# A change to a kernel

A Trainium2 kernel in Tile. Each change is traced through the code before it is run; then its result is given, and at the end why.

## The inputs

From the reference program:

~~~python
D_MODEL = 1024
BATCH = 1
SEQ = 512
DEPTH = 1
GRID_W = 64
HEAD_DIM = 64
NA_HEADS = 8
NA_KH_MAX = 8
NA_KW = 16
NA_QBLK = 16
NA_BAND = 2 * NA_KW
NA_W = NA_HEADS * HEAD_DIM
GQA_HEADS = 8
GQA_KV_HEADS = 2
GQA_QBLK = 128
ROPE_THETA = 10000.0
GQA_Q_W = GQA_HEADS * HEAD_DIM
GQA_KV_W = GQA_KV_HEADS * HEAD_DIM
MEM_TOKENS = 256
MEM_HEADS = 4
MEM_HEAD_DIM = 128
MEM_W = MEM_HEADS * MEM_HEAD_DIM
N_BRANCH = 3
BRANCH_WIDTH = 512
GATE_W = N_BRANCH * D_MODEL
IN_W = 3 * NA_W + GQA_Q_W + 2 * GQA_KV_W + MEM_W + GATE_W
N_EXPERTS = 16
EC_CAPACITY_FACTOR = 2
D_FF_EXPERT = 1024
LN_EPS = 1e-5
RMS_EPS = 1e-6
DN_ALPHA = (2 * DEPTH) ** 0.25
DN_BETA = (8 * DEPTH) ** -0.25
NEG_INF = -1e30
kernel_name = "hybrid_natten_gqa_mem_ec_moe_deepnorm"
_drawn_inputs = setup_inputs
def setup_inputs(seed: int = 0) -> dict:
    key = jax.random.key(seed)
    ks = jax.random.split(key, 20)
    def nrm(k, shape, scale):
        return jax.random.normal(k, shape, jnp.float32) * scale
    return {
        "x": nrm(ks[0], (BATCH, SEQ, D_MODEL), 1.0),
        "mem": nrm(ks[1], (BATCH, MEM_TOKENS, D_MODEL), 1.0),
        "w_in": nrm(ks[2], (DEPTH, D_MODEL, IN_W), D_MODEL ** -0.5),
        "b_gate": nrm(ks[3], (DEPTH, GATE_W), 0.1),
        "na_rpb": nrm(ks[4], (DEPTH, NA_HEADS, 2 * NA_KH_MAX - 1, 2 * NA_KW - 1), 0.05),
        "gqa_q_gain": 1.0 + nrm(ks[5], (DEPTH, HEAD_DIM), 0.1),
        "gqa_k_gain": 1.0 + nrm(ks[6], (DEPTH, HEAD_DIM), 0.1),
        "w_mem_kv": nrm(ks[7], (DEPTH, D_MODEL, 2 * MEM_W), D_MODEL ** -0.5),
        "w_branch": nrm(ks[8], (DEPTH, N_BRANCH, BRANCH_WIDTH, D_MODEL), BRANCH_WIDTH ** -0.5),
        "w_out": nrm(ks[9], (DEPTH, D_MODEL, D_MODEL), D_MODEL ** -0.5 * DN_BETA),
        "ln1_g": 1.0 + nrm(ks[10], (DEPTH, D_MODEL), 0.1),
        "ln1_b": nrm(ks[11], (DEPTH, D_MODEL), 0.02),
        "w_router": nrm(ks[12], (DEPTH, D_MODEL, N_EXPERTS), D_MODEL ** -0.5),
        "w_gate_up": nrm(ks[13], (DEPTH, N_EXPERTS, D_MODEL, 2 * D_FF_EXPERT), D_MODEL ** -0.5),
        "w_down": nrm(ks[14], (DEPTH, N_EXPERTS, D_FF_EXPERT, D_MODEL), D_FF_EXPERT ** -0.5 * DN_BETA),
        "ln2_g": 1.0 + nrm(ks[15], (DEPTH, D_MODEL), 0.1),
        "ln2_b": nrm(ks[16], (DEPTH, D_MODEL), 0.02),
    }
def setup_inputs(seed=0):
    import zlib
    import numpy as np
    out = dict(_drawn_inputs(seed))
    spreads = {}
    factors = {'b_gate': 8.0,
     'na_rpb': 26.693,
     'gqa_q_gain': 8.0,
     'gqa_k_gain': 8.0,
     'ln1_b': 2.799,
     'ln2_b': 2.869}
    for name, (base, spread) in spreads.items():
        noise = np.random.default_rng([zlib.crc32(name.encode()), seed]).standard_normal(out[name].shape)
        drawn = base * np.exp(spread * noise) if base else spread * noise
        out[name] = __import__('jax').numpy.asarray(drawn.astype(out[name].dtype))
    for name, factor in factors.items():
        out[name] = (out[name] * factor).astype(out[name].dtype)
    return out
~~~

## The kernel

This version passes the check below. Parts that the changes do not touch are left out, as marked.

~~~python
import math
from contextlib import ExitStack
import concourse.bass as bass
import concourse.tile as tile
from concourse import mybir
from concourse.masks import make_identity
from concourse._compat import with_exitstack
F32 = mybir.dt.float32
F32R = mybir.dt.float32r
F16 = mybir.dt.float16
I32 = mybir.dt.int32
AF = mybir.ActivationFunctionType
ALU = mybir.AluOpType
AX = mybir.AxisListType
PSUM = bass.MemoryType.PSUM
P = 128
D = 1024
S = 512
KD = 8
NT = 4
NEXP = 16
CAP = 64
DN_ALPHA = 2.0 ** 0.25
LN_EPS = 1e-5
RMS_EPS = 1e-6
NEG = -1e30
RSQRT_SEED = float(0x5F3759DF)
RSQRT_SEED_NEG = float(0x5F3759DF - (1 << 30) - (1 << 22))
N_UNITS = 74
RING = ("E0", "A2", "A3", "A0", "A1", "B0", "B1", "A8", "P", "PT", "A4", "raw", "G0a", "G0b", "G1a", "N", "X", "lo", "A7", "G1b", "Ma",
        "Mb", "VS", "bf")
ONCE = ("G1a", "G1b", "lo")
LEAVE = {"VS": 9, "bf": 9, "Mb": 11}
LAST_ROWS = "Mb"
PAIRED = {"X": ("lo2", "hi3"), "N": ("hiB", "hm")}
N_EARLY = 12
HOMES = {30: "E0", 31: "A5", 32: "A6", 33: "bf", N_UNITS - 1: "A7"}
X_SCALE = 1024.0
A_SCALE = 16384.0
@with_exitstack
def layer_kernel(ctx: ExitStack, tc: tile.TileContext, xt, xn, first0, wu, bgate, rpb, gains, wrt,
                 lnp, lnt, wgu, wdn, csn, nmask, tri, iota, out, dbg=None):
    nc = tc.nc
    dbg = dbg or {}
    def dump(name, ap):
        if name in dbg:
            nc.sync.dma_start(dbg[name], ap)
    cp = ctx.enter_context(tc.tile_pool(name="cp", bufs=1))
    rp = ctx.enter_context(tc.tile_pool(name="rp", bufs=1))
    sp = ctx.enter_context(tc.tile_pool(name="sp", bufs=4))
    ps = ctx.enter_context(tc.tile_pool(name="ps", bufs=1, space=PSUM))
    ctx.enter_context(tc.manual_schedule())
    def R(tag, shape, name, dt=F32, bufs=None):
        return rp.tile(shape, dt, name=name, tag=tag, bufs=bufs)
    PS_BUFS = {"mm": 3, "S0": 1, "S1": 1, "T0": 1, "T1": 1, "Y": 1}
    class Halves:
        def __init__(self, a, b):
            self.t = (a, b)
        def __getitem__(self, ix):
            k = ix[1]
            if isinstance(k, slice):
                h = k.start // 4
                k = slice(k.start - 4 * h, k.stop - 4 * h)
            else:
                h, k = divmod(k, 4)
            return self.t[h][(ix[0], k) + tuple(ix[2:])]
    def RH(tag, name, dt=F32R):
        return Halves(*(R(tag + c, [P, 4, S], name + c, dt) for c in "ab"))
    turn = {"S": 0, "T": 0}
    def PB(tag, name, shape=(P, 512), ix=None):
        if tag in turn:
            if ix is None:
                ix = turn[tag]
                turn[tag] = 1 - ix
            tag += str(ix)
        return ps.tile(list(shape), F32, name=name, tag=tag, bufs=PS_BUFS[tag])
    def small(shape, name, dt=F32, bufs=2):
        return sp.tile(shape, dt, name=name, tag=name, bufs=bufs)
    def hi_lo(hi, lo, src):
        nc.scalar.copy(hi, src)
        nc.vector.tensor_tensor(lo, src, hi.bitcast(F32), op=ALU.subtract)
    def rsqrt(y, v, hv, a):
        rsqrt_seed(y, v, hv)
        rsqrt_steps(y, hv, a)
    def rsqrt_seed(y, v, hv):
        nc.vector.tensor_scalar(y.bitcast(I32), v.bitcast(I32), -0.5, RSQRT_SEED, op0=ALU.mult, op1=ALU.add)
        nc.vector.tensor_scalar(hv, v, -0.5, None, op0=ALU.mult)
    def rsqrt_steps(y, hv, a):
        for _ in range(3):
            nc.vector.tensor_tensor(a, y, y, op=ALU.mult)
            nc.vector.tensor_tensor(a, a, hv, op=ALU.mult)
            nc.vector.scalar_tensor_tensor(y, a, 1.5, y, op0=ALU.add, op1=ALU.mult)
    def rsqrt_col(var, scale):
        v, hv, y, a = (small([P, 1], n) for n in ("rq_v", "rq_h", "rq_y", "rq_a"))
        nc.gpsimd.tensor_scalar(v, var, scale, LN_EPS, op0=ALU.mult, op1=ALU.add)
        nc.gpsimd.tensor_scalar(hv, v, -0.5, None, op0=ALU.mult)
        nc.gpsimd.tensor_scalar(y.bitcast(I32), v.bitcast(I32), -0.5, RSQRT_SEED, op0=ALU.mult, op1=ALU.add)
        for _ in range(3):
            nc.gpsimd.tensor_scalar(a, y, hv, y, op0=ALU.mult, op1=ALU.mult)
            nc.gpsimd.tensor_scalar(y, a, 1.5, y, op0=ALU.add, op1=ALU.mult)
        return y
    twins = {}
    def twin(tag, dt=F32):
        if tag not in twins:
            twins[tag] = [R(tag, [P, 2, 1024], f"{tag}_twin", dt), 0]
        t = twins[tag]
        t[1] += 1
        return t[0][:, (t[1] - 1) % 2]
    def hi_tile(i):
        return R(("hi", "hiB", "hi3")[i % 3], [P, 1024], f"whi{i}", F32R)
    class Stream:
        AHEAD_DMA = 2
        def __init__(self):
            self.nd = 0
            self.ns = 0
            self.used = 0
            self.raw = {}
            self.hl = {}
        def _dma(self):
            i = self.nd
            if 2 <= i < 10:
                if i % 2 == 0:
                    self.wide = R(("A7", "A8", "B0", "B1")[i // 2 - 1], [P, 2, 1024], f"raw{i}")
                t = self.wide[:, i % 2]
            else:
                t = twin("raw")
# ... lines 127 to 131 left out
        def _split(self):
# ... lines 133 to 136 left out
            if i in HOMES:
                both = R(HOMES[i], [P, 2, 1024], f"whl{i}", F32R)
# ... lines 139 to 145 left out
        def prefetch(self, n=2):
            while self.ns < min(N_UNITS, self.used + n):
                self._split()
            while self.nd < min(N_UNITS, self.ns + self.AHEAD_DMA):
# ... lines 150 to 156 left out
    def lo_tile(i):
        if i % 3 == 2:
            return R("lo2", [P, 1024], f"wlo{i}", F32R)
        return twin("lo", F32R)
    after = {}
    ws = Stream()
    fr = [R(t, [P, 2, 768], f"first{j}") for j, t in enumerate(("A2", "Ma"))]
    fh = [R(t, [P, 2, 768], f"firsth{j}", F32R) for j, t in enumerate(("A3", "E0"))]
# ... lines 165 to 195 left out
    warm = PB("Y", "warm")
# ... lines 197 to 246 left out
    ST = {}
    def g_mem():
        ST["A5"] = R("A5", [P, 2, 1024], "mkzs")
        ST["A6"] = R("A6", [P, 2, 1024], "mvzs")
        mk = R("bf", [P, 2, 4, 256], "mkT", F32R)
        mv = ST["A6"][:, 0].rearrange("p (m f) -> p m f", m=2)
        qm = [R(t, [P, 4, S], f"qmT{t}", F32R) for t in ("A2", "Ma")]
        ST.update(mkT=mk, mv=mv, qmT=qm)
# ... lines 255 to 356 left out
    def g_gqa():
        kk = R("A7", [P, 4, S], "kk", F32R)
        b1t = R("B1", [P, 2, 1024], "vgt")
        vg = b1t[:, 0, :512].rearrange("p (m f) -> p m f", m=NT)
        ST.update(khh=kk[:, 0:2], klo=kk[:, 2:4], vg=vg, qs=(R("A4", [P, 4, S], "qs0", F32R), R("A8", [P, 4, S], "qs1", F32R)),
                  rope=(R("VS", [P, 1024], "ropesq"), b1t[:, 1]), zr=R("B0", [P, 2, 1024], "ropeout"))
        for q in range(3):
            us = ws.take(2)
            zs = ST["A5" if q % 2 else "A6"][:, 1, :512 if q == 0 else 1024].rearrange("p (m c) -> p m c", m=NT)
# ... lines 366 to 432 left out
                    nc.gpsimd.tensor_tensor(macc[:, j], macc[:, j], tmp, op=ALU.add)
            if pre:
                yield from pre(jp)
    def g_na_qk(hp):
        if hp == 0:
            ST["nqk"] = R("A0", [P, 4, S], "nqk", F32R)
            ST["nklo"] = R("A1", [P, 2, S], "nklo", F32R)
        st, klo = ST["nqk"], ST["nklo"]
        for i in range(2):
            u, = ws.take()
            ws.prefetch()
            acc = PB("mm", f"nqk{hp}{i}")
            t_unit(acc, u, xh, xl)
            yield
            for h in range(2):
                hb = 64 * h
                lb = 64 - hb
                src = acc[hb:hb + 64]
                if i == 0:
                    q = st[:, h]
                    nc.scalar.activation(q[hb:hb + 64], src, AF.Copy, scale=0.125)
                    nc.vector.scalar_tensor_tensor(q[lb:lb + 64], src, 0.125, q[hb:hb + 64].bitcast(F32),
                                                   op0=ALU.mult, op1=ALU.subtract)
                else:
                    k = st[:, 2 + h]
                    nc.scalar.copy(k[hb:hb + 64], src)
                    nc.scalar.copy(k[lb:lb + 64], src)
                    for o in (hb, lb):
                        nc.vector.tensor_tensor(klo[o:o + 64, h], src, k[o:o + 64].bitcast(F32), op=ALU.subtract)
    def g_na_gates():
        sg = [R("A4", [P, 4, S], "sg0"), R("A7", [P, 4, S], "sg1")]
        ST["sg"] = sg
        for j in range(8):
            ev = gate_piece(0, j, sg[j // 4][:, j % 4])
            yield
            ev()
    def recip_norm(pt, sm, heads):
        rc = small([P, 2], "rc")
        nc.vector.reciprocal(rc, sm)
        for h in range(2):
            nc.vector.tensor_scalar(heads(h), heads(h), rc[:, h:h + 1], None, op0=ALU.mult)
    class MemUnit:
        GROUP = 1
        def __init__(self, hp, m):
            self.hp, self.m = hp, m
        def S(self):
            self.s = PB("S", f"ms{self.hp}{self.m}", (P, 2, 256))
            for h in range(2):
                hh = 2 * self.hp + h
                qh, ql = (t[:, hh, self.m * P:(self.m + 1) * P] for t in ST["qmT"])
                kh, kl = (ST["mkT"][:, i, hh] for i in range(2))
                nc.tensor.matmul(self.s[:, h], qh, kh, start=True, stop=False)
                nc.tensor.matmul(self.s[:, h], qh, kl, start=False, stop=False)
                nc.tensor.matmul(self.s[:, h], ql, kh, start=False, stop=True)
        def soft(self):
            self.p = twin("P")[:, :512].rearrange("p (h c) -> p h c", h=2)
            nm = small([P, 2], "nm")
            self.sm = small([P, 2], "sm")
            nc.vector.tensor_reduce(nm, self.s, axis=AX.X, op=ALU.max, negate=True)
            for h in range(2):
                nc.scalar.activation(self.p[:, h], self.s[:, h], AF.Exp, bias=nm[:, h:h + 1],
                                     accum_out=self.sm[:, h:h + 1])
        def norm(self):
            recip_norm(self.p, self.sm, lambda h: self.p[:, h])
        def T(self):
            self.t = PB("T", f"mt{self.hp}{self.m}", (P, 4, P))
            for i in range(4):
                nc.tensor.transpose(self.t[:, i], self.p[:, i // 2, (i % 2) * P:(i % 2 + 1) * P], ident)
        def tev(self):
            self.pt = twin("PT")[:, :512].rearrange("p (k c) -> p k c", k=4)
            nc.vector.tensor_copy(self.pt, self.t)
        def PV(self, _):
            self.y = PB("Y", f"my{self.hp}{self.m}", (P, 2, P))
            for h in range(2):
                hh = 2 * self.hp + h
                for kc in range(2):
                    nc.tensor.matmul(self.y[:, h], ST["mv"][:, kc, hh * P:(hh + 1) * P], self.pt[:, 2 * h + kc],
                                     start=(kc == 0), stop=(kc == 1))
        def yev(self, _):
            yh, yl = ST["y2"]
# ... lines 513 to 519 stand in the diff
            self.s = []
            for h in range(2):
                g = self.hp // 2
                tok = slice(self.m * P, (self.m + 1) * P)
                q = ST["qs"][g][:, 2 * (self.hp % 2) + h, tok]
                s = PB("S", f"gs{self.hp}{self.m}{h}")
                nc.tensor.matmul(s, q, ST["khh"][:, g], start=True, stop=False)
                nc.tensor.matmul(s, q, ST["klo"][:, g], start=False, stop=True)
                self.s.append(s)
        def soft(self):
            self.p = twin("P").rearrange("p (h c) -> p h c", h=2)
            self.sm = small([P, 2], "sm")
            nm = small([P, 2], "nm")
            for h in range(2):
                nc.vector.tensor_reduce(nm[:, h:h + 1], self.s[h], axis=AX.X, op=ALU.max, negate=True)
                nc.scalar.activation(self.p[:, h], self.s[h], AF.Exp, bias=nm[:, h:h + 1],
                                     accum_out=self.sm[:, h:h + 1])
        def norm(self):
            recip_norm(self.p, self.sm, lambda h: self.p[:, h])
        def T(self):
            self.t = []
            for h in range(2):
                t = PB("T", f"gt{self.hp}{self.m}{h}", (P, 4, P))
                for kc in range(4):
# ... lines 544 to 550 stand in the diff
            self.y = PB("Y", f"gy{self.hp}{self.m}")
            kvh = self.hp // 2
            for j, u in enumerate(group):
                for kc in range(4):
                    for h in range(2):
                        nc.tensor.matmul(self.y[h * 64:h * 64 + 64, j * P:(j + 1) * P],
                                         ST["vg"][:, kc, kvh * 64:kvh * 64 + 64], u.pt[:, h, kc],
                                         start=(kc == 0), stop=(kc == 3))
        def yev(self, group):
            yh, yl = ST["y1"]
            n = len(group) * P
            d = (slice(None), self.hp, slice(self.m * P, self.m * P + n))
            hi_lo(yh[d], yl[d], self.y[:, :n])
    def na_bias(hp):
        bf = R("bf", [P, 2, 8, 48], f"bf{hp}")
        for bq in range(2):
            for c in range(8):
                p0 = bq * 64 + c
                nc.sync.dma_start(bf[p0:p0 + 57:8], bass.AP(
                    tensor=rpb.tensor, offset=rpb.offset + 2 * hp * 8 * 63 + 15 - 8 * bq - c,
                    ap=[[64 * 63, 8], [63, 16], [1, 48]]))
        bm = R("A8" if hp % 2 == 0 else "B1", [P, 2, 3, 256], f"bm{hp}")
        for ty in range(3):
            for h in range(2):
                nc.gpsimd.tensor_tensor(
                    bm[:, h, ty].rearrange("p (b r c) -> p r b c", b=4, r=8),
                    bf[:, h, :, 16 - 8 * ty:48 - 8 * ty].rearrange("p r (b c) -> p r b c", b=4),
                    mask_t[:, ty, None, :].to_broadcast([P, 8, 32]).rearrange("p r (b c) -> p r b c", b=4),
                    op=ALU.add)
        ST[f"bm{hp}"] = bm
    class NaUnit:
        BLK = (0, 1, 3, 4)
        GROUP = 2
        def __init__(self, hp, cp2):
            self.hp, self.cp2 = hp, cp2
            self.id = f"{hp}{cp2}"
        def S(self):
            self.s = [PB("S", f"ns{self.id}{h}", (P, 2, 256)) for h in range(2)]
            for i in range(2):
                cb = 2 * self.cp2 + i
                k0 = self.BLK[cb] * 64
                q = [ST["nqk"][:, h, cb * P:(cb + 1) * P] for h in range(2)]
                for h in range(2):
                    nc.tensor.matmul(self.s[h][:, i], q[h], ST["nqk"][:, 2 + h, k0:k0 + 256], start=True, stop=False)
                for h in range(2):
                    nc.tensor.matmul(self.s[h][:, i], q[h], ST["nklo"][:, h, k0:k0 + 256], start=False, stop=True)
        def soft(self):
            self.p = twin("P").rearrange("p (h i c) -> p h i c", h=2, i=2)
            nm = small([P, 2, 2], "nm4")
            self.sm = small([P, 2, 2], "sm4")
            bm = ST[f"bm{self.hp}"]
            for h in range(2):
                nc.vector.tensor_tensor(self.p[:, h], self.s[h], bm[:, h, self.cp2:self.cp2 + 2], op=ALU.add)
                nc.vector.tensor_reduce(nm[:, h], self.p[:, h], axis=AX.X, op=ALU.max, negate=True)
                for i in range(2):
                    nc.scalar.activation(self.p[:, h, i], self.p[:, h, i], AF.Exp, bias=nm[:, h, i:i + 1],
                                         accum_out=self.sm[:, h, i:i + 1])
        def norm(self):
            rc = small([P, 2, 2], "rc4")
            nc.vector.reciprocal(rc, self.sm)
            for h in range(2):
                for i in range(2):
                    nc.vector.tensor_scalar(self.p[:, h, i], self.p[:, h, i], rc[:, h, i:i + 1], None, op0=ALU.mult)
        def T(self):
            self.t = [PB("T", f"nt{self.id}{h}", (P, 4, P)) for h in range(2)]
            for h in range(2):
                for i in range(2):
                    for kc in range(2):
                        nc.tensor.transpose(self.t[h][:, 2 * i + kc], self.p[:, h, i, kc * P:(kc + 1) * P], ident)
        def tev(self):
            self.pt = twin("PT").rearrange("p (h k c) -> p h k c", h=2, k=4)
            nc.vector.tensor_copy(self.pt[:, 0], self.t[0])
            nc.scalar.copy(self.pt[:, 1], self.t[1])
        def PV(self, group):
            self.y = PB("Y", f"ny{self.id}", (P, 4, P))
            for u in group:
                u.products(self.y[:, 2 * (u.cp2 - self.cp2):])
        def products(self, y):
            for i in range(2):
                cb = 2 * self.cp2 + i
                for kc in range(2):
# ... lines 632 to 635 left out
                    for h in range(2):
                        hh = 2 * self.hp + h
                        nc.tensor.matmul(y[h * 64:h * 64 + 64, i], vt[:, hh * 64:hh * 64 + 64],
                                         self.pt[:, h, 2 * i + kc], start=(kc == 0), stop=(kc == 1))
# ... lines 640 to 644 left out
    class Attn:
# ... lines 646 to 651 left out
        def step(self):
# ... lines 653 to 656 left out
            if b and len(b) < b[0].GROUP and (u or a):
# ... lines 658 to 660 left out
            if b and b[0].GROUP > 1:
                b[0].PV(b)
            if a:
                a.T()
            if b and b[0].GROUP == 1:
                b[0].PV(b)
            if u:
                u.soft()
            if a:
                a.tev()
            if u:
                u.norm()
            if b:
                b[0].yev(b)
                self.ready = []
            if a:
                self.ready = self.ready + [a]
            self.last = u
            return True
        def drain(self):
            while self.step():
                pass
    at = Attn()
    def run(gen, every=0.0, delay=0):
        acc = -every * delay
        for _ in gen:
            acc += every
            while acc >= 1.0:
                acc -= 1.0
                at.step()
            if bg:
                bg.pop(0)()
    class Ring:
        def __init__(self):
            self.order = []
            for e in range(NEXP):
                lead = {NEXP - 2: 3, NEXP - 1: 1}.get(e, 4)
                self.order += [("gu", e, k) for k in range(lead)]
                if e:
                    self.order += [("dn", e - 1, k) for k in range(4)]
                self.order += [("gu", e, k) for k in range(lead, KD)]
            self.order += [("dn", NEXP - 1, k) for k in range(4)]
            self.free = list(RING)
            self.n = 0
            self.t = {}
            self.tag = {}
            self.leave = {t: self.order.index(("gu", e, 0)) for t, e in LEAVE.items()}
        def load(self):
            i = self.n
            kind, e, k = key = self.order[i]
            tag = self.tag[key] = self.free.pop(0)
            if kind == "gu":
                src = wgu[e, k * P:(k + 1) * P, :].rearrange("p (j n) -> p j n", j=2)
            else:
                src = wdn[e, k].rearrange("p (j n) -> p j n", j=2)
            if tag in PAIRED:
                t = [R(g, [P, D], f"{kind}{e}_{k}_{j}") for j, g in enumerate(PAIRED[tag])]
            else:
                full = R(tag, [P, 2, D], f"{kind}{e}_{k}")
                t = [full[:, j] for j in range(2)]
            if tag in PAIRED or i == len(self.order) - 1:
                for j in range(2):
                    nc.sync.dma_start(t[j], src[:, j])
            else:
                nc.sync.dma_start(full, src)
            self.t[key] = t
            self.n += 1
        def upto(self, n):
            while self.free and self.n < min(n, len(self.order)):
                self.load()
        def more(self, limit):
            self.upto(min(limit, self.n + 1))
        def get(self, *key):
            return self.t.pop(key)
        def done(self, *key):
            tag = self.tag.pop(key)
            if tag not in ONCE and not (tag in LEAVE and self.order.index(key) >= self.leave[tag]):
                self.free.append(tag)
            self.upto(len(self.order))
    ring = Ring()
    for i in range(7):
        after[N_UNITS - 14 + i] = [lambda: ring.more(7)]
    run(g_mem())
    ST["y2"] = (R("A0", [P, 4, S], "ymh", F32R), R("A1", [P, 4, S], "yml", F32R))
    at.add([MemUnit(hp, m) for hp in range(2) for m in range(NT)])
    run(g_gqa(), 0.85)
# ... lines 747 to 752 stand in the diff
    at.drain()
    na_bias(0)
    run(g_na_qk(0))
    at.add([NaUnit(0, i) for i in range(2)])
    dump("vg", ST["vg"]); dump("v_na", ST["v_na"])
    dump("ygh", ST["y1"][0].bitcast(F32))
    ST["y0"] = (R("A5", [P, 4, S], "ynh", F32R), R("A6", [P, 4, S], "ynl", F32R))
    def between(jp):
        while at.units:
            at.step()
        if jp < 3:
            na_bias(jp + 1)
            yield from g_na_qk(jp + 1)
            at.add([NaUnit(jp + 1, i) for i in range(2)])
    run(g_branch(1, False, between), 0.5)
    rt = R("bf", [P, 32, 64], "rt")
    aff, pos = (cp.tile([P, NT, NEXP], F32, name=n) for n in ("aff", "pos"))
    wr_t = rt[:, 12:14].rearrange("p a (k e) -> p (a k) e", e=NEXP)
    nc.sync.dma_start(wr_t, wrt)
    lnr = rt[:32, 14:16].rearrange("p a b -> p (a b)")
    nc.sync.dma_start(lnr, lnp.rearrange("a (j n) -> (a j) n", n=P))
    top = rt[:48, 16]
    msk = rt[:, 18].bitcast(F16).rearrange("p (m a e) -> p m a e", m=NT, a=2)
    ones_h = rt[:, 19].bitcast(F16)
    id32 = cp.tile([64, 32], F32R, name="id32")
    lnhl = cp.tile([64, P], F32R, name="lnhl")
    def ln_split():
        for i in (0, 32):
            nc.scalar.copy(id32[i:i + 32], ident[i:i + 32, i:i + 32])
        hi_lo(lnhl[0:32], lnhl[32:64], lnr)
    cnt = rt[:, 2:4].rearrange("p a (m e) -> p m a e", m=NT)
    st_all = rt[:, 5:7].rearrange("p a b -> p (a b)")[:, :96].rearrange("p (m q s) -> p m q s", m=NT, q=4)
    ones_f = rt[:, 7:9].rearrange("p a b -> p (a b)")
    nc.gpsimd.memset(ones_f, 1.0)
    lgA = rt[:, 9].rearrange("p (m e) -> p m e", m=NT)
    rb = rt[:, 10][:, :NEXP]
    wsum = rt[:, 10][:, NEXP:3 * NEXP].rearrange("p (a e) -> p a e", a=2)
    nc.gpsimd.memset(ones_h, 1.0)
    wg_t = rt[:, 2:4].rearrange("p a (k e) -> p (a k) e", e=NEXP)
    wb_t = rt[:, 0:2].rearrange("p a (k e) -> p (a k) e", e=NEXP)
    wg_g = rt[:, 27:31].rearrange("p a b -> p (a b)").rearrange("p (k e) -> p k e", e=32)
    nc.gpsimd.memset(wg_g, 0.0)
    fold = rt[:, 31, :NEXP]
    wps = []
    def router_scale():
        nc.vector.tensor_reduce(fold, ident.rearrange("p (j e) -> p e j", e=32)[:, :NEXP], axis=AX.X, op=ALU.add)
        for i, w in enumerate((wg_t, wb_t)):
            nc.vector.tensor_tensor(w, wr_t, lnT[:, i, :, None].to_broadcast([P, KD, NEXP]), op=ALU.mult)
            nc.vector.tensor_reduce(wsum[:, i], w.rearrange("p k e -> p e k"), axis=AX.X, op=ALU.add)
    def router_sums():
        wps.append(PB("mm", "wps")[:, :2 * NEXP])
        nc.tensor.matmul(wps[0], ones_f, wsum.rearrange("p a e -> p (a e)"), start=True, stop=True)
    def router_centre():
        nc.vector.tensor_copy(rb, wps[0][:, NEXP:])
        nc.vector.scalar_tensor_tensor(wg_g[:, :, :NEXP], wps[0][:, None, :NEXP].to_broadcast([P, KD, NEXP]), -1.0 / D, wg_t,
                                       op0=ALU.mult, op1=ALU.add)
    bg.extend([lambda: None, router_scale, lambda: None, router_sums, router_centre, ln_split])
    run(g_na_gates(), 1.0)
    at.drain()
    dump("ynh", ST["y0"][0].bitcast(F32))
    dump("macc", ST["macc"])
    mhl = [R(t, [P, 2, KD, P], f"mhl{m}", F32R) for m, t in enumerate(("G0a", "G0b", "G1a", "G1b"))]
    macc = ST["macc"]
    def g_na_proj():
        for jp in range(4):
            u, = ws.take()
            ws.prefetch()
            for jj in range(2):
                j = 2 * jp + jj
                acc = proj_piece(u, jj, *ST["y0"], f"pr0{j}")
                yield
                tmp = R("tmp", [P, S], f"tm0{j}", bufs=2)
                nc.vector.scalar_tensor_tensor(tmp, ST["sg"][j // 4][:, j % 4], 1.0, acc, op0=ALU.add, op1=ALU.mult)
                nc.vector.tensor_tensor(tmp, tmp, macc[:, j], op=ALU.add)
                for m in range(NT):
                    nc.scalar.copy(mhl[m][:, 0, j], tmp[:, m * P:(m + 1) * P])
                    nc.gpsimd.tensor_tensor(mhl[m][:, 1, j], tmp[:, m * P:(m + 1) * P], mhl[m][:, 0, j].bitcast(F32),
                                            op=ALU.subtract)
    tri_t = R("VS", [P, NT, S], "tri_t", F16)
    nc.scalar.dma_start(tri_t, tri)
    X1 = []
    def load_x1(h):
        X1.append(R("M" + "ab"[h], [P, 2, D], f"x1{h}"))
        nc.sync.dma_start(X1[h], xn[:, 2 * h:2 * h + 2])
    def x1(m):
        return X1[m // 2][:, m % 2]
    for i, f in enumerate((lambda: load_x1(0), lambda: load_x1(1), lambda: ring.more(8), lambda: ring.more(9),
                           lambda: ring.more(10))):
        after[N_UNITS - 5 + i] = [f]
    run(g_na_proj())
    a01, a23 = (rt[:48, i:j].rearrange("p a b -> p (a b)") for i, j in ((22, 24), (24, 27)))
    nc.gpsimd.memset(a01, 0.0)
    nc.gpsimd.memset(a23, 0.0)
    XT, LG = {}, {}
    mvs = rt[:, 20, :2 * NT].rearrange("p (m a) -> p m a", m=NT)
    rs_h, rs_y, rs_a, nmx, sme, rce = (rt[:, 20, 8 * i:8 * i + NT] for i in range(1, 7))
    def r_transpose(m, k0, n=4):
        t = R("tmp", [P, n, P], f"x1T{m}{k0}", bufs=2)
        tp = PB("T", f"x1t{m}{k0}", (P, n, P))
        for j in range(n):
            k = k0 + j
            nc.tensor.transpose(tp[:, j], x1(m)[:, k * P:(k + 1) * P], ident)
            XT[m, k] = t[:, j]
        nc.scalar.copy(t, tp)
    lgt = R("t", [P, NT, P], "lgT")
    lgT = {(m, 0): lgt[:, m] for m in range(NT)}
    lgT.update({(m, 4): rt[:, r:r + 2].rearrange("p a b -> p (a b)") for m, r in enumerate((0, 2, 12))})
    def r_groups(m, k0):
        gp = PB("mm", f"lgt{m}{k0}")[:, :P]
        for j in range(4):
            nc.tensor.matmul(gp[32 * j:32 * j + 32], wg_g[:, k0 + j], XT.pop((m, k0 + j)), start=True, stop=True)
        nc.scalar.copy(lgT[m, k0], gp)
    def r_fold(m):
        LG[m] = PB("mm", f"lg{m}")
        for k0 in (0, 4):
            nc.tensor.matmul(LG[m][:, :NEXP], lgT[m, k0], fold, start=(k0 == 0), stop=(k0 == 4))
    def r_rest(m, k0, n):
        if k0 == 4:
            LG[m] = PB("mm", f"lg{m}")
            nc.tensor.matmul(LG[m][:, :NEXP], lgT[m, 0], fold, start=True, stop=False)
        for k in range(k0, k0 + n):
            nc.tensor.matmul(LG[m][:, :NEXP], XT.pop((m, k)), wg_g[:, k, :NEXP], start=False, stop=(k == 7))
    def wo_evac(m, acc, c0, n, q):
        x = x1(m)[:, c0:c0 + n]
        nc.vector.scalar_tensor_tensor(x, x, 2.0 * DN_ALPHA, acc[:, :n], op0=ALU.mult, op1=ALU.add)
        nc.vector.bn_stats(st_all[:, m, q], x)
    def row_scale(ms, nq):
        c = slice(ms[0], ms[-1] + 1)
        for m in ms:
            nc.vector.bn_aggr(mvs[:, m], st_all[:, m, :nq])
        yield
        hv, y, a = rs_h[:, c], rs_y[:, c], rs_a[:, c]
        nc.vector.tensor_scalar(hv, mvs[:, c, 1], 4.0 * LN_EPS, -0.5, op0=ALU.add, op1=ALU.mult)
        yield
        nc.vector.tensor_scalar(y.bitcast(I32), hv.bitcast(I32), -0.5, RSQRT_SEED_NEG, op0=ALU.mult, op1=ALU.add)
        yield
        for i in range(3):
            if len(ms) == 1:
                nc.vector.tensor_scalar(a, y, hv, y, op0=ALU.mult, op1=ALU.mult)
                yield
                nc.vector.tensor_scalar(y, a, 1.5, y, op0=ALU.add, op1=ALU.mult)
            else:
                nc.vector.tensor_tensor(a, y, y, op=ALU.mult)
                nc.vector.tensor_tensor(a, a, hv, op=ALU.mult)
                yield
                nc.vector.scalar_tensor_tensor(y, a, 1.5, y, op0=ALU.add, op1=ALU.mult)
            yield
    def affinity(ms):
        ex = {m: LG[m][:, NEXP:2 * NEXP] for m in ms}
        for m in ms:
            nc.vector.scalar_tensor_tensor(lgA[:, m], LG.pop(m)[:, :NEXP], rs_y[:, m:m + 1], rb, op0=ALU.mult,
                                           op1=ALU.add)
        c = slice(ms[0], ms[-1] + 1)
        nc.vector.tensor_reduce(nmx[:, c], lgA[:, c], axis=AX.X, op=ALU.max, negate=True)
        for m in ms:
            nc.scalar.activation(ex[m], lgA[:, m], AF.Exp, bias=nmx[:, m:m + 1], accum_out=sme[:, m:m + 1])
        yield
        nc.vector.reciprocal(rce[:, c], sme[:, c])
        for m in ms:
            nc.vector.scalar_tensor_tensor(aff[:, m], ex[m], rce[:, m:m + 1], ones_f[:, :NEXP], op0=ALU.mult, op1=ALU.mult)
        yield
    def r_back(m):
# ... lines 915 to 921 stand in the diff
    def norm_cols(ms):
        c = slice(ms[0], ms[-1] + 1)
        nc.gpsimd.tensor_scalar(r13[:, c], rs_y[:, c], X_SCALE, None, op0=ALU.mult)
        for m in ms:
            nc.gpsimd.tensor_scalar(nb_t[:, m:m + 1], mvs[:, m, 0:1], r13[:, m:m + 1], -1.0, op0=ALU.mult, op1=ALU.mult)
    def x1_norm(m):
        nc.scalar.activation(x1(m), x1(m), AF.Identity, bias=nb_t[:, m:m + 1], scale=r13[:, m:m + 1])
        nc.scalar.copy(XH[:, m], x1(m))
        for h in range(2):
            c = slice(h * 512, h * 512 + 512)
            nc.gpsimd.tensor_tensor(XL[:, m, c], x1(m)[:, c], XH[:, m, c], op=ALU.subtract)
    XH, XL = (R(t, [P, NT, D], f"x{t}", F16) for t in ("A5", "A6"))
    def wo_part(acc, m, u, kp, c, n, hooks={}):
        h, lo = (x.rearrange("p (k c) -> p k c", k=2) for x in u)
        for k in range(2):
            kk = 2 * kp + k
            hooks.get(kk, lambda: None)()
            nc.tensor.matmul(acc, mhl[m][:, 0, kk], h[:, k, c:c + n], start=(kk == 0), stop=False)
            nc.tensor.matmul(acc, mhl[m][:, 0, kk], lo[:, k, c:c + n], start=False, stop=False)
            nc.tensor.matmul(acc, mhl[m][:, 1, kk], h[:, k, c:c + n], start=False, stop=(kk == KD - 1))
    accs = [PB(("mm", "mm", "mm", "Y")[m], f"wo{m}") for m in range(NT)]
    for kp in range(4):
        u, = ws.take()
        ws.prefetch(2)
        for m in range(NT):
            wo_part(accs[m], m, u, kp, 0, 512)
            if kp == 3:
                wo_evac(m, accs[m], 0, 512, 0)
                if m == 3:
                    r_groups(0, 0)
                    r_groups(1, 0)
                if m:
                    r_transpose(m - 1, 0)
    us = ws.take(2)
    ws.prefetch(2)
    us += ws.take(2)
    ring.upto(N_EARLY + 3)
    def w_rest(m, c, n, q, hooks={}):
        acc = PB("S", f"woc{m}{c}")
        for kp in range(4):
            wo_part(acc[:, :n], m, us[kp], kp, c, n, hooks)
        wo_evac(m, acc, 512 + c, n, q)
    def rounds(src, lead, dst, back):
        for r in range(8):
            win = src[:, lead - 8 * (r + 1) if lead else 0:]
            b = 56 - 8 * r if back else 8 * r
            t = fresh[:, b:b + 8] if back and r == 0 else dst[:, b:b + 8]
            old = fresh[:, 56:] if lead and r == 0 else win
            nc.vector.max(out=t, in_=old)
            yield
            if r < 7:
                nc.vector.match_replace(out=win, in_to_replace=t, in_values=old, imm_value=-1.0)
                yield
    def steps(*gens):
        for g in gens:
            next(g, None)
    def all_of(g):
        for _ in g:
            pass
    def keep_warm(n, bank="T"):
        warm2 = PB(bank, "warm2")
        for _ in range(n):
            nc.tensor.matmul(warm2[:, :P], ident, ident, start=True, stop=True)
    w_rest(0, 0, 512, 1, {2: lambda: r_transpose(3, 0), 5: then(lambda: r_groups(2, 0), lambda: r_groups(3, 0))})
    w_rest(1, 0, 512, 1, {2: lambda: r_transpose(0, 4)})
    all_of(row_scale((0, 1), 2))
    norm_cols((0, 1))
    w_rest(2, 0, 512, 1, {1: lambda: r_transpose(1, 4), 3: then(lambda: r_groups(0, 4), lambda: r_groups(1, 4)),
                          4: then(lambda: r_fold(0), lambda: r_fold(1), lambda: all_of(affinity((0, 1))))})
    fresh = None
    s2 = row_scale((2,), 2)
    seg = rounds(a01, 0, a23[:, 0:64], True)
    def sort_first():
        nonlocal fresh
        fresh = PB("Y", "fresh")[:48, :192]
        nc.scalar.copy(fresh, a23)
        for _ in range(8):
            steps(s2, seg)
        steps(seg, seg)
    w_rest(3, 0, 384, 1, {1: then(lambda: r_back(0), lambda: r_back(1), sort_first), 2: lambda: r_transpose(2, 4),
# ... lines 1002 to 1080 left out
    def gather(pr):
# ... lines 1082 to 1087 left out
        for f in range(KD):
            g = PB({3: "S", 4: "T"}.get(f, "mm"), f"ga{pr}{f}", ix=int(pr == 0))[:, :P]
# ... lines 1090 to 1102 left out
        gp = PB("Y", f"gw{pr}")[:, :6]
# ... lines 1104 to 1111 left out
    def gate_up(e, ks):
        pr, i = divmod(e, 2)
        if ks[0] == 0:
            GU[e] = tuple(PB(t, f"{n}{e}", ix=0 if e == NEXP - 1 and t == "S" else e % 2) for t, n in (("S", "g"), ("T", "u")))
# ... lines 1116 to 1157 left out
    def down(e):
        y = PB("Y", f"y{e}")
# ... lines 1160 to 1209 left out
    def combine(pr, other):
        yh, yl = YP.pop(pr)
        g = GT.pop(pr)
        for i in range(2 * NT):
            m, o = divmod(i, 2)
            c = slice(o * 512, (o + 1) * 512)
            cb = PB({3: "S", 4: "T"}.get(i, "mm"), f"cb{pr}{m}{o}", ix=other)
# ... lines 1217 to 1221 left out
    def last_tables():
        row, tab = (R(t, [P, 2, D], n) for t, n in zip(("VS", "bf"), ("ln2row", "last")))
        ST.update(g2=row[:, 0], b2=row[:, 1], gB=tab[:, 0, :512], bB=tab[:, 0, 512:], junk=tab[:, 1, :512],
                  pair=tab[:, 1, 512:640], diff=tab[:, 1, 640:768],
                  pick=tab[:, 1, 768:].rearrange("p (m s) -> p m s", m=NT))
# ... lines 1227 to 1245 left out
        ST.update(half=half, base=base)
# ... lines 1247 to 1257 left out
        at = PB("mm", "rowat")
# ... lines 1259 to 1263 left out
    class Rows:
# ... lines 1265 to 1287 left out
        def down(self):
            ys = PB("Y", f"y{E - 1}a"), PB("T", f"y{E - 1}b", ix=0)
# ... lines 1290 to 1292 left out
        def combine(self, m):
            for o, (_, c) in enumerate(HALVES):
                cb = PB("T" if (m, o) == (1, 1) else "mm", f"cbe{m}{o}", ix=0)
# ... lines 1296 to 1316 left out
    def last_rows(h, hT):
# ... lines 1318 to 1321 left out
        t, d = PB("T", "lastst", ix=0)[:, :2], PB("Y", "lastd")[:, :1]
# ... lines 1323 to 1432 left out
def _prep(inp):
# ... lines 1434 to 1467 left out
    assert len(units) == N_UNITS
# ... lines 1469 to 1488 left out
    memt = np.asarray(inp["mem"])[0].T.reshape(8, 128, 256).swapaxes(0, 1)
    return {
        "xt": xp.T.reshape(8, 128, 512).swapaxes(0, 1),
# ... lines 1492 to 1494 left out
        "bgate": np.asarray(inp["b_gate"])[0].reshape(24, 128).T,
# ... lines 1496 to 1499 left out
        "lnt": np.stack([np.asarray(inp[n])[0].reshape(8, 128).T for n in ("ln1_g", "ln1_b")], 1),
# ... lines 1501 to 1523 left out
~~~

## The check

Each version is built for the chip and then run in the instruction-level simulator with its race detector on. The run must end, and the outputs must be finite and agree with the reference within bounds. A version can fail by a data race, a semaphore race, a deadlock, NaN or inf, wrong values, a read of memory that it has not written, or a refusal by the build. The simulator fills memory that was never written with NaN and refuses most reads of bytes that still belong to an earlier tile. Tile gives a tile its slot at its first write; tiles of one tag take their slots in the order in which the code first writes them, while other ready work may be reordered; a deadlock over slots is found when the kernel is built. The race detector takes semaphore waits and drains, with what follows from them, as order. Queue order serves between TensorE's matmuls and transposes, except in the row-tile case below; on another engine it does not order a compute instruction's write after an earlier compute instruction's read, whatever the distance. It also counts as data races, when nothing orders them, two engines on one PSUM bank and 32-partition quadrant, reads included; two matmuls from different row tiles of one tiling mode into one bank and quadrant; and two Pool instructions in which different Q7 cores both read or both write the same 16 partitions, the cores being counted from each operand's start partition. A wait on an engine's compute instruction covers its earlier compute instructions. Most reads of SBUF or PSUM bytes last written under another tensor's name are refused, padding included.

## Change 1, to the kernel above

~~~diff
--- before.py
+++ after.py
@@ -513,7 +513,7 @@
             d = (slice(None), slice(2 * self.hp, 2 * self.hp + 2), slice(self.m * P, (self.m + 1) * P))
             hi_lo(yh[d], yl[d], self.y)
     class GqaUnit:
-        GROUP = 2
+        GROUP = 4
         def __init__(self, hp, m):
             self.hp, self.m = hp, m
         def S(self):
@@ -544,7 +544,8 @@
                     nc.tensor.transpose(t[:, kc], self.p[:, h, kc * P:(kc + 1) * P], ident)
                 self.t.append(t)
         def tev(self):
-            self.pt = twin("PT").rearrange("p (h k c) -> p h k c", h=2, k=4)
+            pt = ST["pt"][self.m - 2] if self.m > 1 else twin("PT")
+            self.pt = pt.rearrange("p (h k c) -> p h k c", h=2, k=4)
             nc.vector.tensor_copy(self.pt[:, 0], self.t[0])
             nc.scalar.copy(self.pt[:, 1], self.t[1])
         def PV(self, group):
@@ -747,6 +748,8 @@
     at.drain()
     dump("ymh", ST["y2"][0].bitcast(F32))
     ST["y1"] = (R("A2", [P, 4, S], "ygh", F32R), R("A3", [P, 4, S], "ygl", F32R))
+    more_pt = R("bf", [P, 2, 1024], "more_pt")
+    ST["pt"] = [more_pt[:, i] for i in range(2)]
     at.add([GqaUnit(hp, m) for hp in range(4) for m in range(NT)])
     run(g_branch(2, True), 1.0, 4)
     run(g_na_v(), 1.0)
@@ -915,7 +918,7 @@
         if m == 3:
             nc.tensor.transpose(fresh[:NEXP, 64:], aff[:, m], ident)
             return
-        ap = PB("T" if m == 2 else "Y", f"ap{m}")
+        ap = PB("T" if m else "Y", f"ap{m}")
         nc.tensor.transpose(ap[:NEXP, :P], aff[:, m], ident)
         nc.scalar.copy(fresh[32:32 + NEXP, 64:] if m == 2 else a01[32 * m:32 * m + NEXP], ap[:NEXP, :P])
     nb_t, r13 = rt[:, 21, :NT], rt[:, 21, 8:8 + NT]
~~~

### Trace

1. The diff, hunk by hunk.
 - `GROUP = 4` in `GqaUnit`: four token tiles share one `PV`, so `self.y` (tag `Y`, one bank) is filled for j = 0..3.
 - `tev`: units with m = 2, 3 write `ST["pt"][m - 2]`, and m = 0, 1 keep `twin("PT")`.
 - New tile `more_pt = R("bf", [P, 2, 1024])`, tag `bf`, one slot, 8 KiB per partition.
 - `r_back`: `ap1` moves from tag `Y` to tag `T`, advancing `turn["T"]` once more.

2. Group of four: does the output fit? `self.y[h * 64:h * 64 + 64, j * P:(j + 1) * P]` with j = 3 ends at column 512, and 512 fp32 are 2 KiB, one bank. `yev` has n = 4·128 = 512 and `self.m` = 0 for the group's first unit, so it writes tokens 0..511 of `yh[:, hp]`, which is [P, 4, 512]. The shapes agree.

3. Is a `pt` overwritten before the group's `PV`? m = 0 and m = 1 take the two halves of `PT`; m = 2 and m = 3 take the two halves of `more_pt`. The eight memory units consumed `PT` an even number of times. The next group's m = 0 reaches `tev` in a step where `b[0].PV(b)` is issued earlier for GROUP > 1. `if b and b[0].GROUP > 1:` ahead of `a.tev()` closes this.

4. Operands. `more_pt` is F32, as the twin is; the evacuations are PSUM to SBUF on VectorE and ScalarE. Each half is fully written by its two copies before `PV` reads it under the same name. Nothing illegal there.

5. Who else uses the single `bf` slot? In code order, as far as `na_bias(0)`: `mkT` (g_mem), `more_pt`, the home of unit 33 (`HOMES = {30: "E0", 31: "A5", 32: "A6", 33: "bf", ...}`, allocated by `both = R(HOMES[i], [P, 2, 1024], f"whl{i}", F32R)`), then `bf0` of `na_bias(0)`. `mkT` is last read by the memory units, and `at.drain()` stands before `more_pt`, so that handover is ordered.

6. When is unit 33 split? Units hold as many values as 128 columns of a 1024-row weight: memory K and V 8, memory q 4, GQA 6 (`for q in range(3)` with `ws.take(2)`), which gives 18. Branch 2 has 8 gate units and 4 projection units, giving 30. NA V has 512 columns, so it is units 30 to 33, exactly the four with homes. `prefetch` splits while `self.ns < self.used + n`, so with n = 2 unit 33 is split at latest by `g_na_v`, before that generator's last products. The body of `g_na_v` is left out, but unit 33 must be split before it is consumed there.

7. When is `more_pt` last touched? Sixteen units are added; unit index 15 (hp 3, m 3) writes `more_pt[:, 1]` one step after its `S`, and its `PV` follows in the next. `run(g_branch(2, True), 1.0, 4)` makes one step per yield less four. Eight gate and eight projection pieces at a yield each give 16 − 4 = 12 steps. Four pieces in `g_na_v` at two yields each make 20. Step 16 issues `S` of index 15; step 17 issues its `tev`, and step 18 its `PV`, both in `g_na_v`. The yield counts are partly in hidden lines.

8. Do the two lifetimes overlap? First writes: `more_pt` at the `tev` of index 2, about step 4; then `whl33` in or just before `g_na_v`, while indices 14 and 15 still have to write `more_pt`. With one slot, the first write of `whl33` waits for the release of `more_pt`, which needs the last `tev` and `PV`. That `tev` is `nc.vector.tensor_copy` and `nc.scalar.copy`, later in the written order, which `tc.manual_schedule()` makes each engine keep. The splitter and the NA V products stand ahead, so the wait feeds on itself: a cycle.

9. Could the order be the reverse, with `whl33` before `more_pt`? Unit 33 is 15 units beyond the 18 consumed when `more_pt` is first written, and `prefetch` runs about two ahead. No.

10. `ap1` on `T`: `ap0` stays on `Y`, each is evacuated by a copy to `a01`, and `fresh` takes `Y` after `ap0`. The extra turn only swaps banks of short-lived tiles; no open group shares them in the printed lines.

11. Weighing: the grouping and the transposed bank hold. The `bf` slot is claimed by unit 33 while the last GQA group still needs `more_pt`; in the order that `tc.manual_schedule()` fixes, this does not depend on timing. The forecast is a slot deadlock found at the build.

Verdict before the run: it deadlocks (chance of passing: 6 in 100).

### Result

The version deadlocked.

~~~text
DeadlockException: Deadlock detected!
Tile whl33_2009 (needed by I-2010, InstTensorCopy from kernel.py::80) is waiting for a slot of tag 'bf' of pool 'rp' (bufs=1); all of that tag's slots are held by more_pt_1166.
If the tiles on a line above must be live at the same time, raise bufs= for their tag or give some of them another tag.
  line 1522, in kernel: with tile.TileContext(nc) as tc:
~~~

## Trying a fix

Steps 5 to 8 found this. The message has `whl33`, written by I-2010, waiting for the one slot of `bf`, held by `more_pt`. Change 1 keeps that tile in use until the last group's `PV`. This repair lets `bf` go before unit 33 is split, so later groups need other dead bytes that printed lines guarantee.

~~~diff
--- before.py
+++ after.py
@@ -545,5 +545,12 @@
                 self.t.append(t)
         def tev(self):
-            pt = ST["pt"][self.m - 2] if self.m > 1 else twin("PT")
+            k = self.hp + self.m - 3
+            if self.m < 2:
+                pt = twin("PT")
+            elif k < 0:
+                pt = ST["pt"]
+            else:
+                c = 2 * (k % 2)
+                pt = ST["qs"][k // 2][:, c:c + 2].bitcast(F32).rearrange("p a b -> p (a b)")
             self.pt = pt.rearrange("p (h k c) -> p h k c", h=2, k=4)
             nc.vector.tensor_copy(self.pt[:, 0], self.t[0])
@@ -749,6 +756,5 @@
     dump("ymh", ST["y2"][0].bitcast(F32))
     ST["y1"] = (R("A2", [P, 4, S], "ygh", F32R), R("A3", [P, 4, S], "ygl", F32R))
-    more_pt = R("bf", [P, 2, 1024], "more_pt")
-    ST["pt"] = [more_pt[:, i] for i in range(2)]
+    ST["pt"] = R("bf", [P, 1024], "more_pt")
     at.add([GqaUnit(hp, m) for hp in range(4) for m in range(NT)])
     run(g_branch(2, True), 1.0, 4)
~~~

`more_pt` now serves only hp 0, m 2, and its `PV` comes long before unit 33. For m = 3 the transposes take the query columns of their own hp, whose four `S` are past; for m = 2 those of hp - 1, whose `PV` is past. Each is 1024 elements, and no tile is added. New risks are a left-out claim on `A4`, which is now held until the third group's `PV`, and the float32 view of `qs`. The moved `ap1` remains untested. Chance of passing: 77 in 100.

The patched version was refused by the build.

~~~text
DOES NOT COMPILE: [INTERNAL_ERROR] [NCC_INLA001] Unhandled exception with message: === BIR verification failed ===
Reason: Instruction output is consumed by FP32r matmult I-1312 but is not rounded to FP32r
Instruction: I-1552
Opcode: TensorCopy
Instruction Source: (TensorCopy: I-1552)Source Kernel "kernel:"File "kernel.py",line 556
Output index: 0
Argument AP:
Access Pattern: [[2048,128],[1,512]]
Offset: 0
Memory Location: {qs0_532}@SB<0,36864>(128x8192)#Internal DebugInfo: <qs0_532||[128, 4, 512]>
[cut]
~~~

### A second try, on top of the first

The slot fault no longer shows, since the build went on to verification; the first patch fell short on dtype. The message says that TensorCopy I-1552 writes `qs0` at offset 0 over 512 elements without rounding to FP32r, while matmul I-1312 reads that memory location as FP32r. `bitcast(F32)` changes the view, but the location remains `qs0`, an F32R tile that the `S` matmuls read. Rounding the probabilities would lose precision, so they need F32 tiles under names of their own. Counting one `S` per step, the fourth unit's `PV` comes in step 6 and the eighth's in step 10, within the 12 steps of branch 2, so `bf` can serve hp 0 and 1. `S` of step 8 is the last reader of `qs0`, and the third group first needs its extra bytes in step 12. A fresh tile of tag `A4` fits there, until `sg0` follows the drain.

~~~diff
--- before.py
+++ after.py
@@ -545,12 +545,7 @@
                 self.t.append(t)
         def tev(self):
-            k = self.hp + self.m - 3
-            if self.m < 2:
-                pt = twin("PT")
-            elif k < 0:
-                pt = ST["pt"]
-            else:
-                c = 2 * (k % 2)
-                pt = ST["qs"][k // 2][:, c:c + 2].bitcast(F32).rearrange("p a b -> p (a b)")
+            if self.m == 2 and self.hp % 2 == 0:
+                ST["pt"] = R("A4" if self.hp else "bf", [P, 2, 1024], f"more_pt{self.hp}")
+            pt = ST["pt"][:, self.m - 2] if self.m > 1 else twin("PT")
             self.pt = pt.rearrange("p (h k c) -> p h k c", h=2, k=4)
             nc.vector.tensor_copy(self.pt[:, 0], self.t[0])
@@ -756,5 +751,4 @@
     dump("ymh", ST["y2"][0].bitcast(F32))
     ST["y1"] = (R("A2", [P, 4, S], "ygh", F32R), R("A3", [P, 4, S], "ygl", F32R))
-    ST["pt"] = R("bf", [P, 1024], "more_pt")
     at.add([GqaUnit(hp, m) for hp in range(4) for m in range(NT)])
     run(g_branch(2, True), 1.0, 4)
~~~

Both extra tiles are F32 with F32 writers and readers, and each takes 8 KiB of a slot that already has that size. Within a tile, a half is rewritten by the next group only after the earlier `PV` is issued. `bf` is free before `g_na_v` splits unit 33, if the left-out yields match the count. The risks are a left-out use of `A4` before the final drain, and wrong values or a race from the moved `ap1`, which no run has reached. Chance of passing: 80 in 100.

The patched version passed the check.

The pass confirms that the two F32 tiles and their slots in `bf` and `A4` meet the check, with the group of four kept; the patched version was not run on a chip. The patch cures the fault and gives up no part of the change. The tries inferred the 12 steps of branch 2 and the free `A4` partly from left-out lines. The `ap1` hunk passed only with the rest.

## Why change 1 failed

The message states the rule that decides the slot fault: tiles that must be live together cannot share a tag with one slot. Before the change, `bf` was idle between the memory units, whose last read of `mkT` is issued by the end of the `at.drain()` before `more_pt`, and the split of unit 33, so each handover had a finished tile behind it. The exact chain of waits is likely only, since the message names the slot and not the waits.

The first try showed a second rule, from the build's verifier: what a copy writes to a memory location that an FP32r matmul reads must be rounded to FP32r. The `bitcast(F32)` changed how the bytes were named in the copy, not the location they belong to. A tile of its own may reuse the tag with another dtype, as `sg0` does in `A4`.

On a chip. The build stops while the instructions are being ordered, so no program exists and nothing reaches a chip.

The trace in hindsight. The forecast was right. Steps 5 to 8 decided it. Step 6 has a slip that does not touch the outcome: units 30 to 33 are not exactly the ones with homes, since `HOMES` has a fifth key, `N_UNITS - 1`, in `A7`. Step 9 has one wrong count: 18 units are consumed where `more_pt` is created, but by steps 7 and 8 its first write comes at about the fourth step, some eight yields into branch 2, when more units have been taken, so unit 33 is then fewer than 15 units ahead. Its conclusion that `more_pt` comes first stands, as the message shows `more_pt` holding the slot.

The unit count in step 6 (18 taken before branch 2, then 12, so NA V is 30 to 33) leans on bodies that are left out, as does the yield count in step 7; the `HOMES` keys 30 to 33 support the first. The chain of waits in step 8 is likely, not shown.

The open doubts on the group of four and on `ap1` in tag `T` are settled for the check: the patched version keeps both.

To carry over. When a change puts a new long-lived tile into an existing tag with one slot, list every tile of that tag, those allocated through a table such as `HOMES` included, and check that the new tile's last access comes before the next one's first write. Where dead bytes are reused instead, check also that no FP32r matmul reads the tile they belong to, unless what is written there is rounded.
